# A change to a kernel

A Trainium2 kernel in Tile. Each change is traced through the code before it is run; then its result is given, and at the end why.

## The inputs

From the reference program:

~~~python
D_MODEL = 1024
BATCH = 1
SEQ = 1024
DEPTH = 2
N_A = DEPTH // 2
N_B = DEPTH - N_A
MEM_LEN = 256
MEM_HEADS = 4
MEM_DH = D_MODEL // (2 * MEM_HEADS)
MEM_WIDTH = MEM_HEADS * MEM_DH
GLA_HEADS = 4
GLA_DV = D_MODEL // (2 * GLA_HEADS)
GLA_DK = GLA_DV // 2
GLA_QK = GLA_HEADS * GLA_DK
GLA_V = GLA_HEADS * GLA_DV
GLA_RANK = 16
GLA_TAU = 16.0
GLA_CHUNK = 64
NSA_HEADS = 8
NSA_GROUPS = 2
NSA_HPG = NSA_HEADS // NSA_GROUPS
NSA_DH = D_MODEL // (2 * NSA_HEADS)
NSA_WIDTH = NSA_HEADS * NSA_DH
KV_WIDTH = NSA_GROUPS * NSA_DH
CMP_BLOCK = 32
CMP_STRIDE = 16
CMP_HIDDEN = 256
SEL_BLOCK = 64
SEL_TOPN = 16
WINDOW = 512
Q_BLOCK = 128
FFN_DIM = ((8 * D_MODEL // 3 + 127) // 128) * 128
CONV_WIDTH = 3
EPS = 1e-6
A_PROJ = 2 * GLA_QK + 2 * GLA_V + GLA_RANK + MEM_WIDTH
B_PROJ = NSA_WIDTH + 3 * NSA_HEADS + MEM_WIDTH
SHARED_KV_PROJ = 6 * KV_WIDTH
kernel_name = 'yoco_gla_nsa_hybrid'
F32 = jnp.float32
~~~

The reference program's inputs, by name, type and shape:

~~~text
x: float32 [1, 1024, 1024]
mem: float32 [1, 256, 1024]
g_mix: float32 [2, 1024]
g_ffn: float32 [2, 1024]
g_mem: float32 [2, 1024]
w_mem_kv: float32 [2, 1024, 1024]
w_up: float32 [2, 1024, 5632]
conv_w: float32 [2, 3, 2816]
conv_b: float32 [2, 2816]
w_down: float32 [2, 2816, 1024]
a_w_in: float32 [1, 1024, 2064]
a_w_alpha: float32 [1, 16, 256]
a_b_alpha: float32 [1, 256]
a_g_head: float32 [1, 128]
a_w_out: float32 [1, 1024, 1024]
g_kv: float32 [1024]
w_kv: float32 [1024, 768]
pe_k: float32 [32, 64]
pe_v: float32 [32, 64]
w_ck1: float32 [2048, 256]
w_ck2: float32 [256, 64]
w_cv1: float32 [2048, 256]
w_cv2: float32 [256, 64]
b_w_in: float32 [1, 1024, 1048]
b_w_out: float32 [1, 1024, 1024]
g_final: float32 [1024]
~~~

## The kernel

This version passes the check below. Parts that the changes do not touch are left out, as marked.

~~~python
from contextlib import ExitStack
import concourse.bass as bass
import concourse.tile as tile
from concourse import mybir
from concourse._compat import with_exitstack
F32 = mybir.dt.float32
F32R = mybir.dt.float32r
U8 = mybir.dt.uint8
AF = mybir.ActivationFunctionType
ALU = mybir.AluOpType
AX = mybir.AxisListType
P = 128
# ... lines 13 to 16 left out
NF = 22
# ... lines 18 to 52 left out
):
# ... lines 54 to 75 left out
    def blend(*gens):
        live = [[0.0, total, g] for g, total in gens]
# ... lines 78 to 86 left out
    def weave(*gens):
        drain(blend(*gens))
# ... lines 89 to 91 left out
    def drain(g):
        for _ in g:
            pass
    def take(g, n):
        for _, y in zip(range(n), g):
            yield y
# ... lines 98 to 166 left out
    def proj(ps, w, h):
        drain(projg(ps, w, h))
# ... lines 169 to 282 left out
    class MemKV:
        def __init__(self, l):
            self.l = l
        def load(self, eng):
# ... lines 287 to 295 left out
            if self.l == 1:
                drain(self.prepare())
# ... lines 298 to 367 left out
    PRE = 6
# ... lines 369 to 562 left out
    def mix_a():
# ... lines 564 to 611 left out
        def qkv_a(half, h, eng=None):
            kt, qt = V(s="gk"), V(s="gq")
# ... lines 614 to 650 left out
            yield from blend((values(half, h), 21.0), (take(g, (0, 9)[half]), 6.0))
        def values(half, h):
            pv = [PS("gv") for _ in range(4)]
            for k2 in range(4):
                wr, wl = wload(a_wv[k2], s="wv")
                for i in range(2):
                    k = 2 * k2 + i
                    r = wr[:, hs(i)]
                    lo = wl[:, hs(i)]
                    for c in range(4):
                        hr, hl = h[k][0][:, c * P : (c + 1) * P], h[k][1][:, c * P : (c + 1) * P]
                        mm(pv[c], hr, r, start=(k == 0), stop=False)
                        mm(pv[c], hr, lo, start=False, stop=False)
                        mm(pv[c], hl, r, start=False, stop=(k == KT - 1))
                        for _ in range(2):
                            if between:
                                between.pop(0)()
                    if half == 1:
                        yield 2.6
                if half == 0:
                    yield 5.2
            for c2 in range(2):
                v = V(s="vt")
                for i in range(2):
                    c = 2 * c2 + i
                    nc.scalar.activation(v[:, hs(i)], pv[c], AF.Copy, scale=rst[half][:, c : c + 1])
                    vts[half].append(v[:, hs(i)])
# ... lines 678 to 928 left out
        drain(take(st, 8))
        qa = qkv_a(0, h[0], nc.sync)
        drain(take(qa, 9))
        mf = U(s="mskf")
        for to, src in ((cs, cst), (idu, kst[:, : 2 * P]), (wal, w_alpha), (mf[:, :448], msk)):
# ... lines 934 to 936 left out
        weave((take(qa, 3), 3.9), (st, 6.0))
# ... lines 938 to 941 left out
        for half in range(2):
            def fill():
# ... lines 944 to 958 left out
                else:
# ... lines 960 to 964 left out
                    yield from beside(take(op0, 16), att, 0, 3)
# ... lines 966 to 970 left out
    def ffn(l, blocks_, after):
# ... lines 972 to 1160 left out
        us = [Up(i, 2 <= i < PRE) for i in range(NF)]
# ... lines 1162 to 1218 left out
        for i in range(2, PRE):
            order += [us[PRE + i - 2], us[i]]
        order += us[2 * PRE - 2 :] + [None]
        pair = us[:2]
# ... lines 1223 to 1232 left out
        for u in us[2 : PRE - 1]:
            each([u], "pre", "pre2")
        us[PRE - 1].pre()
# ... lines 1236 to 1238 left out
        us[PRE - 1].pre2(pair[0].begun)
# ... lines 1240 to 1270 left out
        def fetch(i, to, src):
            d = nc.sync.dma_start(to, src)
            follow(d, prior[0] if i != 2 else us[-1].stored, "order")
# ... lines 1274 to 1456 left out
        prior[0] = us[-2].stored
        drain(take(d, 5 * NP + 1))
        return after(d, nn, ends)
    def after_ffn0(d, nn, segs=None):
# ... lines 1461 to 1470 left out
        drain(take(d, 9))
        weave((take(d, 6), 16.2), (take_x(0, range(4)), 4.0))
        weave((take(d, 4), 10.8), (take_x(0, range(4, 8)), 4.0))
        drain(norm(0))
        drain(d)
# ... lines 1476 to 1481 left out
    def mix_b(second, h, rs, rst):
# ... lines 1483 to 1522 left out
        drain(front(1))
# ... lines 1524 to 1581 left out
                mm(
                    ps[0:64, 128 + g * 64 : 192 + g * 64],
                    hid[1][:, ht, g * 64 : (g + 1) * 64],
                    c2[:, 1, ht * 64 : (ht + 1) * 64],
                    start=(ht == 0),
                    stop=(ht == 1),
                )
        for g, t in enumerate(cw):
            pk = ps[0:64, g * 64 : g * 64 + 64]
            r, lo = (t[0:64, j, P:W] for j in range(2))
            nc.scalar.activation(r, pk, AF.Copy)
            nc.vector.tensor_tensor(lo, pk, f(r), ALU.subtract)
            nc.vector.tensor_copy(t[64:128, :, P:W], f(t)[0:64, :, P:W])
        nc.scalar.activation(vc[0:64, 0, :], ps[0:64, 128:256], AF.Copy)
        nc.vector.tensor_copy(vc[64:128, 1, :], vc[0:64, 0, :])
        kss = wp.tile([P, 1024], F32, tag="wrl", name=nm("kss"), bufs=6)
        ksw = wp.tile([P, 1024], F32, tag="raw", name=nm("ksw"), bufs=4)
        nc.gpsimd.dma_start(kss, kst[:, K_S : K_S + 1024])
        nc.gpsimd.dma_start(ksw[:, : K_ALL - K_W], kst[:, K_W:K_ALL])
        q2 = [[None, None] for _ in range(4)]
        late_split = []
        def queries(m):
            def evac(half, pq):
                ps = U(s="qf")
                nc.vector.tensor_tensor(ps, pq, rs[half], ALU.mult)
                t = q2[m][half] = V(F32R, "q2")
                def split(g):
                    sc = 0.125 * 2.0 ** (m + 4 * g + 1)
                    a, b = rows[g], rows[1 - g]
                    nc.scalar.activation(t[a, hs(g)], ps[a, :], AF.Copy, scale=sc)
                    nc.vector.scalar_tensor_tensor(t[b, hs(g)], ps[a, :], sc, f(t)[a, hs(g)], ALU.mult, ALU.subtract)
                for g in range(2):
                    if (m, half) == (3, 1):
                        late_split.append(lambda g=g: split(g))
                    else:
                        split(g)
            return evac
        def dense_queries(ms):
            for m in ms:
                yield from halves(wtile(b_w[m], "wq", G_B), queries(m), "q")
        drain(beside(dense_queries((0, 1)), att, 1, 3))
        val = [None] * 2
        def values(half, cs_):
            pv = [PS("nv") for _ in cs_]
            NG = 256 + 24
            for k2 in range(4):
                raw = wraw(kv_v[k2], 2 * NG, "wnv")
                eng = nc.gpsimd if half else nc.vector
                rv = raw[:, : 2 * NG].rearrange("p (i c) -> p i c", i=2)
                for c0, c1, gain in ((0, 256, G_KV), (256, NG, G_B)):
                    part = rv[:, :, c0:c1]
                    g = cs[:, gain + 2 * k2 : gain + 2 * k2 + 2].unsqueeze(2).broadcast_to([P, 2, c1 - c0])
                    eng.tensor_tensor(part, part, g, ALU.mult)
                wr, wl = wsplit(raw[:, : 2 * NG], 2 * NG, "wnv")
                for i in range(2):
                    k = 2 * k2 + i
                    r = wr[:, i * NG : (i + 1) * NG]
                    lo = wl[:, i * NG : (i + 1) * NG]
                    for ps, c in zip(pv, cs_):
                        hr, hl = h[half][k][0][:, c * P : (c + 1) * P], h[half][k][1][:, c * P : (c + 1) * P]
                        o = ps[:, :NG]
                        mm(o, hr, r, start=(k == 0), stop=False)
                        mm(o, hr, lo, start=False, stop=False)
                        mm(o, hl, r, start=False, stop=(k == KT - 1))
                    yield 0.7 * len(cs_)
            for ps, c in zip(pv, cs_):
                if val[half] is None:
                    val[half] = V(s="val")
                tok = rst[half][:, c : c + 1]
                nc.scalar.activation(val[half][:, c * 256 : (c + 1) * 256], ps[:, :256], AF.Copy, scale=tok)
                nc.vector.tensor_scalar(ope[:, 4 * half + c, :], ps[:, 256:NG], tok, -87.0, ALU.mult, ALU.max)
                yield 0.1
            og = ope[:, 4 * half + cs_[0] : 4 * half + cs_[-1] + 1, :]
            nc.scalar.activation(og, og, AF.Exp, scale=-1.0)
            nc.vector.tensor_scalar(og, og, 1.0, None, ALU.add)
        def portion(g, budget):
            while budget > 0:
                try:
                    y = next(g)
                except StopIteration:
# ... lines 1662 to 1668 stand in the diff
        class Unit:
            def __init__(self, u, qt):
                self.u, self.qt = u, qt
            def beside_comp(self):
                g, qt = self.u // 2, self.qt
                if visit[g] != qt:
                    visit[g] = qt
                    for j, keys_ in enumerate((kr, kl)):
                        nc.gpsimd.tensor_copy(cw[g][:, j, 0:P], f(keys_[1][g])[:, qt * P : (qt + 1) * P])
                return cw[g]
            def first(self, before=None):
                u, qt = self.u, self.qt
                owed = before.factors() if before else iter(())
                nbank = 0
                g = u // 2
                nw = min(qt + 1, 5)
                ncmp = 32 if qt < 4 else 64
                mn = S([P, 2, 5], s="nmn", bufs=4)
                sm = self.sm = S([P, 2, 3], s="nsm", bufs=4)
                last = self.beside_comp()
                self.sc = []
                for i in range(2):
                    hd = 2 * u + i
                    slope = 2.0 ** -(hd + 1)
                    qh = q2[hd % 4][qt // 4][:, hs(g)]
                    q = qh[:, (qt % 4) * P : (qt % 4 + 1) * P]
                    ss = V(s="ss")
                    sw = ss[:, 384:] if qt < 3 else V(s="sw")
                    oc = self.oc = 384 if qt < 3 else 640
                    self.sc.append((ss, sw))
                    def comp(i):
                        return self.sc[0][1][:, oc + 64 * i : oc + 64 * i + 64]
                    def bias(ps, ap, out, init, acc):
                        return nc.vector.tensor_tensor_reduce(out, ps, ap, -slope, init, ALU.add, ALU.min, acc)
                    near = [[(nw - 1) * P], [0]] if nw > 3 else [[(nw - 1) * P, 0][1 if nw == 1 else 0 :]]
                    for br, (t, n, banks) in enumerate(((ss, qt + 1, [[w * P] for w in split_keys(qt + 1)]), (sw, nw, near))):
                        kg = kr[br][g]
                        lg = kl[br][g]
                        t0 = (qt + 1 - n) * P
                        base = (7 - qt) * P if br == 0 else (5 - n) * P
                        kb = (kss, ksw)[br]
                        o = 0
                        init = 1e25
                        for pi, bank in enumerate(banks):
                            ps = PS("sc")
                            c = 0
                            for w in bank:
                                if w > 0:
                                    a, b = kg[:, t0 + o + c : t0 + o + c + w], lg[:, t0 + o + c : t0 + o + c + w]
                                else:
                                    w = P
                                    a, b = last[:, 0, :], last[:, 1, :]
                                n_ = a.shape[-1]
                                mm(ps[:, c : c + n_], q, a, start=True, stop=False)
                                mm(ps[:, c : c + n_], q, b, start=False, stop=True)
                                c += w
                            acc = mn[:, i, 2 * br + pi : 2 * br + pi + 1]
                            met = bias(ps[:, :c], kb[:, base + o : base + o + c], t[:, o : o + c], init, acc)
                            init = acc
                            o += c
                            if br == 1 and bank[-1] == 0:
                                cb = K_C - K_W + (7 - qt) * 8
                                bias(ps[:, c : c + 64], ksw[:, cb : cb + 64], comp(i), 1e25, mn[:, i, 4:5])
                            nbank += 1
                            if nbank >= 2:
                                step = next(owed, None)
                                if nbank == 2 and step is not None:
                                    follow(step, met, "order")
                            yield 1.0
                        src = t[:, : n * P]
                        nc.scalar.activation(src, src, AF.Exp, bias=init, scale=-1.0, accum_out=sm[:, i, 1 + br : 2 + br])
                        if br == 1:
                            nc.scalar.activation(
                                comp(i), comp(i), AF.Exp, bias=mn[:, i, 4:5], scale=-1.0, accum_out=sm[:, i, 0:1]
                            )
                drain(owed)
            def factors(self):
                u, qt = self.u, self.qt
                nw = min(qt + 1, 5)
                ncmp = 32 if qt < 4 else 64
                rc = S([P, 2, 3], s="nrc", bufs=4)
                smf, rcf = self.sm.rearrange("p a b -> p (a b)"), rc.rearrange("p a b -> p (a b)")
                met = nc.vector.scalar_tensor_tensor(rcf, smf, 1e-30, ope[:, qt, 6 * u : 6 * u + 6], ALU.max, ALU.mult)
                nc.vector.reciprocal(rcf, rcf)
                yield met
                for i in range(2):
                    ss, sw = self.sc[i]
                    comp = self.sc[0][1][:, self.oc + 64 * i : self.oc + 64 * i + ncmp]
                    for br, src in ((1, ss[:, : (qt + 1) * P]), (2, sw[:, : nw * P]), (0, comp)):
                        if br == 0 or (br == 2 and i == 1 and qt >= 4):
                            nc.gpsimd.tensor_scalar(src, src, rc[:, i, br : br + 1], None, ALU.mult)
                        elif br == 2 and i == 0:
                            nc.scalar.activation(src, src, AF.Copy, scale=rc[:, i, br : br + 1])
                        else:
                            nc.vector.tensor_scalar(src, src, rc[:, i, br : br + 1], None, ALU.mult)
                    yield met
            def second(self):
                u, qt = self.u, self.qt
                nw = min(qt + 1, 5)
                items = [(0, k, k * P) for k in range(qt + 1)]
                items += [(1, qt + 1 - nw + k, k * P) for k in range(nw)]
                items.append((2, 0, self.oc))
                self.sent = []
                for n, two in enumerate([items[n : n + 2] for n in range(0, len(items), 2)]):
                    px = PS("npt")
                    c = 0
                    for br, k, o in two:
                        for i in range(1 if br == 2 else 2):
                            nc.tensor.transpose(px[:, c : c + P], self.sc[i][min(br, 1)][:, o : o + P], ident)
                            c += P
                    pf = U(s="pf")
                    if n % 3 == (0 if qt == 3 else 1):
                        self.turned = nc.vector.tensor_copy(pf[:, :c], px[:, :c])
                    else:
                        self.turned = nc.scalar.activation(pf[:, :c], px[:, :c], AF.Copy)
                    self.sent.append((two, pf))
                    yield 0.45
            def third(self):
                u, qt = self.u, self.qt
                g = u // 2
                acc = PS("no")
                items = [(pf, a * 256, br, k) for two, pf in self.sent for a, (br, k, o) in enumerate(two)]
                for n, (pf, c, br, k) in enumerate(items):
                    for i in range(2):
                        if br == 2:
                            v, p = vc[:, i, g * 64 : g * 64 + 64], pf[:, c : c + P]
                        else:
                            v = val[k // 4][:, (k % 4) * 256 + (2 * br + g) * 64 : (k % 4) * 256 + (2 * br + g + 1) * 64]
                            p = pf[:, c + i * P : c + (i + 1) * P]
                        m = mm(
                            acc[i * 64 : i * 64 + 64, :P],
                            v,
                            p,
                            start=(n == 0),
                            stop=(n == len(items) - 1),
                            skip_group_check=True,
                        )
                        if n < 2:
                            follow(m, self.turned, "order")
# ... lines 1808 to 1815 stand in the diff
        op0 = out_proj(b_wo, 0, x_d, nn[0], om0)
        gq = dense_queries((2, 3))
        def early():
            yield from values(1, (0, 1))
            yield from values(1, (2, 3))
# ... lines 1821 to 1832 stand in the diff
                drain(ga)
            if i < n:
                gens.append((units[i].first(units[i - 1] if i else None), 1.0 * (min(units[i].qt // 4, 1) * 4 + 4)))
            if i == n:
                drain(units[n - 1].factors())
            if i >= 2:
                gens.append((units[i - 2].second(), 0.9 * ((units[i - 2].qt + 1 + min(units[i - 2].qt + 1, 5)) / 2 + 1)))
            if i == n:
                gens.append((om_prep(0, om0, ready), 8.0))
            if i == n + 1:
                gens.append((take(op0, 4), 2.6))
            weave(*gens)
            if i == n - 1:
                get = reload(om_d, 0)
                ready = [get(k) for k in range(4)]
            if i >= 2:
                units[i - 2].third()
        return second_half(op0, b_wo, x_d, nn, C_FFN + 8)
    def store(o, k, seg):
        t0, w = seg
        nc.sync.dma_start(out[k : k + o.shape[1], :, t0 : t0 + w].rearrange("k p t -> p k t"), o)
    def finish(seg, rs):
        t0, w = seg
        for k in range(KT):
            if k % 2 == 0:
                o = V(s="fin").rearrange("p (k t) -> p k t", k=2)
            xv = xs[k][:, t0 : t0 + w]
            nc.vector.scalar_tensor_tensor(o[:, k % 2], xv, col(C_FIN + k), rs, ALU.mult, ALU.mult)
            if k % 2 == 1:
                store(o, k - 1, seg)
            yield 1.0
    def gained_x(seg, k0):
        t0, w = seg
        o = V(s="fin").rearrange("p (k t) -> p k t", k=4)
        for k in range(4):
            nc.scalar.activation(o[:, k], xs[k0 + k][:, t0 : t0 + w], AF.Copy, scale=col(C_FIN + k0 + k))
        return o
    def closed(o, k0, seg, rs, parts=(0, 2), past=None):
        for k in parts:
            part = o[:, k : k + 2]
            m = nc.vector.tensor_tensor(part, part, rs.unsqueeze(1).broadcast_to(list(part.shape)), ALU.mult)
            if past is not None:
                follow(m, past, "order")
            store(part, k0 + k, seg)
    def after_ffn1(d, nn, segs):
        drain(take(d, 11))
        def first():
            yield from finish(segs[0], nn[0].done(True))
        weave((first(), 9.0), (take(d, 6), 16.2))
        high = [gained_x(seg, 4) for seg in segs[1:]]
        drain(take(d, 4))
        low = gained_x(segs[1], 0)
        drain(take(d, 1))
        rs = nn[1].done()[:, : segs[1][1]]
        drain(take(d, 1))
        closed(high[0], 4, segs[1], rs)
        drain(take(d, 1))
        closed(low, 0, segs[1], rs, (0,))
        drain(d)
        closed(low, 0, segs[1], rs, (2,), final_x[0])
        rs = nn[2].done()[:, : segs[2][1]]
        low = gained_x(segs[2], 0)
        closed(high[1], 4, segs[2], rs)
        closed(low, 0, segs[2], rs)
    b = ffn(0, mix_a(), after_ffn0)
    ffn(1, mix_b(*b), after_ffn1)
def _layout(a):
    import numpy as np
    def mt(w):
        n = w.shape[1] // P
        return w.reshape(KT, P, n, P).transpose(2, 1, 0, 3).reshape(n, P, KT * P)
    def mv(w):
        n = w.shape[1]
        return w.reshape(4, 2, P, n).transpose(0, 2, 1, 3).reshape(4, P, 2 * n)
    def cols(v):
        return v.reshape(-1, P).T
    i = {}
    f32 = np.float32
    i["x"] = a["x"][0].T.reshape(KT, P, T)
    i["mem"] = a["mem"][0].T.reshape(KT, P, 256).transpose(1, 0, 2)
# ... lines 1913 to 1989 left out
~~~

## The check

Each version is built for the chip and then run in the instruction-level simulator with its race detector on. The run must end, and the outputs must be finite and agree with the reference within bounds. A version can fail by a data race, a semaphore race, a deadlock, NaN or inf, wrong values, a read of memory that it has not written, or a refusal by the build. The simulator fills memory that was never written with NaN and refuses most reads of bytes that still belong to an earlier tile. Tile gives a tile its slot at its first write; tiles of one tag take their slots in the order in which the code first writes them, while other ready work may be reordered; a deadlock over slots is found when the kernel is built.

## Change 1, to the kernel above

~~~diff
--- before.py
+++ after.py
@@ -1662,7 +1662,8 @@
                     return
                 budget -= y
                 yield y
-        drain(values(0, range(4)))
+        gv = values(0, range(4))
+        drain(take(gv, 2))
         def split_keys(n):
             return [n] if n <= 4 else [(n + 1) // 2 if n != 7 else 4, n // 2 if n != 7 else 3]
         visit = [None] * 2
@@ -1808,8 +1809,8 @@
                 o = U(s="no")
                 nc.scalar.activation(o[:, :P], acc[:, :P], AF.Copy)
                 nc.sync.dma_start(om_d[u, :, qt * P : (qt + 1) * P], o[:, :P])
-        units = [Unit(u, qt) for us in ((0, 2), (1, 3)) for qt in range(3) for u in us]
-        units += [Unit(u, qt) for qt in range(3, 8) for u in range(4)]
+        units = [Unit(u, qt) for us in ((0, 2), (1, 3)) for qt in range(4) for u in us]
+        units += [Unit(u, qt) for qt in range(4, 8) for u in range(4)]
         n = len(units)
         nn = [Norm(), Norm()]
         om0 = []
@@ -1821,12 +1822,14 @@
         ga = early()
         for i in range(n + 2):
             gens = []
-            if i < 6:
-                gens.append((portion(gq, 3.5), 3.5))
-            if i == 6:
+            if i == 0:
+                gens.append((gv, 17.0))
+            if 1 <= i < 8:
+                gens.append((portion(gq, 3.5 if i < 3 else 2.6), 3.5 if i < 3 else 2.6))
+            if i == 8:
                 drain(gq)
-            if 6 <= i < 16:
-                gens.append((portion(ga, 1.08), 1.08))
+            if 8 <= i < 16:
+                gens.append((portion(ga, 2.8), 2.8))
             if i in (15, 16):
                 late_split.pop(0)()
             if i == 16:
~~~

### Trace

**1. Hunks in order.**
- Hunk 1: `drain(values(0, range(4)))` becomes a held generator `gv`, advanced by two yields. It touches four `PS("nv")` tiles, the `wnv` raw and split tiles, `val[0]` and `ope[:, 0:4, :]`.
- Hunk 2: `range(3)`/`range(3, 8)` become `range(4)`/`range(4, 8)`. It changes the order of units, and so of the `ss`, `sw`, `nmn`, `nsm`, `nrc`, `pf`, `no` and `cw` uses.
- Hunk 3: `gv` is woven at i=0, `gq` runs at i=1..7 and is drained at 8, and `ga` runs at i=8..15 with budget 2.8.

**2. Does `take(gv, 2)` lose or skip a step?** `take` is `zip(range(n), g)`. The range is asked first, so its exhaustion does not pull a third item from `gv`. The name `gv` keeps the generator alive. `values` yields once per `i`, so two yields cover k2=0: k=0 and k=1 have been issued on four banks with `start=(k == 0)`. The remainder starts at k2=1, k=2, with `start=False`. Accumulation therefore continues in the same four tiles and ends with `stop` at k=7.

**3. Remaining cost of `gv`.** Six yields of 0.7*4=2.8 make 16.8, and four of 0.1 make 17.2, against the declared 17.0. The total only sets proportion if `blend` runs its generators to exhaustion. Its body is left out, but `weave` is `drain(blend(...))`, and other totals are approximate too: `second` yields 0.45 per pair against a total formed with 0.9 and halves. The Exp and add on `og` come after the last yield and need that exhaustion.

**4. Can a bank's accumulation be broken by interleaving at i=0?** `units[0].first()` writes `PS("sc")` tiles with `start=True`. Clearing of `has_written` covers a whole 2 KiB bank on the quadrants written, as the Trainium skill's PSUM page says. PSUM tiles are padded to one bank, so a live `nv` tile and a live `sc` tile are in different banks. The open sums keep their bits. Each `nv` bank holds one group over columns 0..279.

**5. PSUM slots at i=0.** Four `nv` tiles are live beside the `sc` stream. Unit (0,0) has qt=0, so `split_keys(1)`=[1] and `near`=[[0]]: two `sc` tiles per head, four in turn. Their consumers are the two `bias` calls, which read `kss`, `ksw` and `ps` and need nothing from `gv`. No `npt`, `no` or `q` tile is requested in this trip: `gq` was moved to i=1, and `second` starts at i=2. The tag map of `PS` is left out. If `nv` and `sc` shared only four slots, the build would deadlock; the printed lines do not show such a map. With eight banks, four `nv` leave four.

**6. Are all readers of `val[0]` and `ope` after `gv`?** `factors` of unit 0 is first advanced inside `first` of unit 1, at i=1; it reads `ope[:, 0, 0:6]`. `third` of unit 0 runs at i=2 and reads `val[0]`. `gv` finishes in the i=0 weave, so both names are filled. `second` at i=2 needs only the scaled `ss`/`sw`.

**7. The new unit list.** Entries 0..7 are (0,0),(2,0),(0,1),(2,1),(0,2),(2,2),(0,3),(2,3). Entries 8..15 are the same for u=1,3. Entry 16 is (0,4), 17 is (1,4), 18 is (2,4), 19 is (3,4), and the last, 31, is (3,7). The count is 8+8+16=32, equal to the former 6+6+20. Every (u, qt) appears once.

**8. Is q2 ready?** `hd % 4` is 0 or 1 for u=0 and u=2, so entries 0..7 read `q2[0]` and `q2[1]`, filled by `dense_queries((0, 1))`. Entry 8 is (1,0) and reads `q2[2][0]`, then `q2[3][0]`. `drain(gq)` stands under `if i == 8`, before `first` of that unit is appended. So both are filled before that unit reads them.

**9. Late splits.** `q2[3][1]` is allocated by `gq` but split at i=15 (g=0) and i=16 (g=1). The list has both lambdas by i=8. Its first readers are entry 17, (1,4), g=0, and entry 19, (3,4), g=1. Entry 15 is (3,3), which reads half 0. The written data come before each reader.

**10. `ga`.** `values(1, ...)` yields 1.4 for each of eight steps per pair. Budget 2.8 gives two yields per trip, about sixteen in eight trips, and the remainder goes to the drain at i=16. `val[1]` is first wanted for k=4, by `third` of entry 16 at i=18; `ope[:, 4, :]` is wanted at i=17. At i=8 `gq` is drained before `ga` is appended, so the `q` and `nv` uses stay apart as before.

**11. Comparison keys in `cw`.** At i=8 `visit[0]` is 3 and qt is 0, so columns 0..127 are rewritten; each later pair rewrites as well. The matmuls that read the former keys are earlier in program order, and Tile tracks the write after read. Entry 16 has qt=4 against `visit[0]`=3 and also refreshes. No stale window results.

**12. qt=3 units at 6 and 7.** They take `sw = V(s="sw")` and `oc`=640; nw=4 fills columns 0..511 and the compressed parts occupy 640..767, without overlap. `sw` was first wanted at i=12, after `gq`; now it is wanted at i=6, while `gq` still reads `h[1]`. Would `sw` share slots with something `gq` still holds? The body of `V` is left out, so this cannot be decided. In the printed flow `ss` was already taken beside `gq`.

**13. Staging slots.** `ksw` holds one of four `raw` and `kss` one of six `wrl` in both versions, allocated before `gv`. `gv` is alone among weight streams at i=0; `gq` and `ga` do not overlap it. `val[0]` is now first written after `ss` tiles of unit 0; `val[1]` was already written among `ss` tiles.

**14. Weighing.** No certain fault appears in data order, shape or count. The riskiest new access is `factors` on `ope` and `third` on `val[0]`, closed by `gens.append((gv, 17.0))` under `i == 0` with `weave(*gens)` draining it. What remains possible is a slot cycle: four `nv` beside `sc`, or the earlier `sw`. The forecast is a pass, with deadlock as the main alternative.

Verdict before the run: it passes the check (chance of passing: 75 in 100).

### Result

The version passed the check.

## Why change 1 passed

A near version read memory that it had not written, or went out of bounds:

~~~text
RuntimeError: Attempt to read data for sbuf tensor ope_8604 (id: 827) accessed memory that's uninitialized
~~~

From that version to this one:

~~~diff
--- before.py
+++ after.py
@@ -1823,10 +1823,8 @@
         for i in range(n + 2):
             gens = []
-            if i < 2:
-                gens.append((portion(gv, 8.4), 8.4))
-            if i == 2:
-                drain(gv)
-            if 2 <= i < 8:
-                gens.append((portion(gq, 3.5 if i < 6 else 2.6), 3.5))
+            if i == 0:
+                gens.append((gv, 17.0))
+            if 1 <= i < 8:
+                gens.append((portion(gq, 3.5 if i < 3 else 2.6), 3.5 if i < 3 else 2.6))
             if i == 8:
                 drain(gq)
~~~

The delicate read is in `factors`: `ope[:, qt, 6 * u : 6 * u + 6]`. `first` of unit 1 advances `factors` of unit 0 at i=1, once `nbank >= 2`, which is its second score bank. The four `ope` writes, the Exp on `og` and the add of 1.0 stand at the end of `values`, after all eight `k` yields.

The passing version appends all that remains of `gv` at i=0. `weave` drains the blend, so these writes are issued before i=1.

The near version gave `gv` only `portion(gv, 8.4)` at i=0 and again at i=1. After the first two yields 17.2 remained: six of 2.8 and four of 0.1. One budget covers three or four of the 2.8 yields, by float rounding, so no `ope` write was issued at i=0. At i=1 the rest ran beside `first` of unit 1, whose second bank comes early, and `drain(gv)` at i=2 was too late. The message names `ope` as uninitialized. The reader is likely that `scalar_tensor_tensor`, as the message gives no instruction.

The deciding rule comes from code and message: a dependency tracker cannot make a read wait for a write issued later in the program. `third` reads `val[0]` only at i=2, and `drain(gq)` at i=8 precedes the first reader of `q2[2]`.

On a chip. No chip run of this version is shown, and a pass in the simulator leaves that open.

The trace in hindsight. The forecast was right. Step 6 decided it: it placed the first `ope` read inside `first` of unit 1 at i=1 and the end of `gv` at i=0, exactly the order that the near version lost.

Step 5 is false in "the two `bias` calls": at qt=0 each head makes three, one for branch 0, one for branch 1 and one for `comp(i)`, so six in the unit. The count of `sc` tiles, four, holds.

Step 3 rested on the left-out body of `blend`, step 5 on the tag map of `PS`, and steps 12 and 13 on `V` and the weight helpers. The pass settles for the build and simulator that four open `nv` tiles beside `sc`, and the earlier `sw`, form no slot cycle.

To carry over. When a drained producer becomes a generator woven with its consumers, find the trip of the earliest read, including reads advanced from the next unit's `first`, and check that the producer's final writes, after its last large yields, are issued in an earlier trip or by a drain ahead of that read in the same trip.
